# A change to a kernel

A Trainium2 kernel in raw Bass. Each change is traced through the code before it is run; then its result is given, and at the end why.

## The inputs

From the reference program:

~~~python
D_MODEL = 1024
BATCH = 1
SEQ = 256
DEPTH = 2
CTX_LEN = 256
GRID_W = 64
MLA_HEADS = 8
MLA_NOPE = 64
MLA_ROPE = 32
MLA_V = 64
MLA_QK = MLA_NOPE + MLA_ROPE
Q_LORA = 768
KV_LORA = 256
NA_HEADS = 8
NA_DIM = 64
NA_KH = 8
NA_KW = 16
D_FF = 4 * D_MODEL
N_BRANCH = 2
ROPE_BASE = 10000.0
ROPE_PAIRS = MLA_ROPE // 4
EPS = 1e-6
Q_BLOCK = 128
OFF_CQ = N_BRANCH * D_MODEL
OFF_CKV = OFF_CQ + Q_LORA
OFF_KR = OFF_CKV + KV_LORA
OFF_NA = OFF_KR + MLA_ROPE
IN_COLS = OFF_NA + 3 * NA_HEADS * NA_DIM
N_MEM = 256
GROUP_WIDTH = 512
D_MIX = 4 * GROUP_WIDTH
NORM_EPS = 1e-6
RET_HEADS = 4
RET_HEAD_DIM = 128
RET_CHUNK = 128
SSD_HEADS = 8
SSD_HEAD_DIM = 64
SSD_GROUPS = 2
SSD_STATE = 128
SSD_CONV = 4
SSD_CHUNK = 128
SSD_BC = SSD_GROUPS * SSD_STATE
SSD_CONV_DIM = GROUP_WIDTH + 2 * SSD_BC
SSD_NORM_GROUP = GROUP_WIDTH // SSD_GROUPS
DT_MIN = 1e-3
DT_MAX = 1e-1
A_INIT_MIN = 1.0
A_INIT_MAX = 16.0
SB_HEADS = 4
SB_HEAD_DIM = 128
SB_BLOCK = 128
MEM_HEADS = 4
MEM_HEAD_DIM = 128
def setup_inputs(seed=0):
    out = dict(first_inputs(seed))
    for name, value in second_inputs(seed + 1).items():
        if name != "x":
            out[name + "_2"] = value
    return out
def setup_inputs(seed=0):
    import zlib
    import numpy as np
    out = dict(_drawn_inputs(seed))
    spreads = {}
    factors = {'g_qa': 8.0,
     'g_mla_q': 8.0,
     'g_mla_k': 8.0,
     'g_na_q': 8.0,
     'g_na_k': 8.0,
     'rpb': 8.0,
     'pre_norm_g_2': 2.781,
     'post_norm_g_2': 4.782,
     'conv_b_2': 4.294,
     'd_skip_2': 200.0,
     'ssd_norm_g_2': 18.338,
     'mem_norm_g_2': 8.0}
    for name, (base, spread) in spreads.items():
        noise = np.random.default_rng([zlib.crc32(name.encode()), seed]).standard_normal(out[name].shape)
        drawn = base * np.exp(spread * noise) if base else spread * noise
        out[name] = jnp.asarray(drawn.astype(out[name].dtype))
    for name, factor in factors.items():
        out[name] = (out[name] * factor).astype(out[name].dtype)
    return out
~~~

## The kernel

This version passes the check below. Parts that the changes do not touch are left out, as marked.

~~~python
from contextlib import ExitStack
import numpy as np
import concourse.bass as bass
from concourse import mybir
F32 = mybir.dt.float32
ALU = mybir.AluOpType
ACT = mybir.ActivationFunctionType
AXX = mybir.AxisListType.X
P = 128
D, L, T, TC = 1024, 2, 256, 256
KT = D // P
TT = T + TC
# ... lines 13 to 15 left out
FF = 4 * D
EPS = 1e-6
RING, SLOT = 5, 2048
BANKS = 8
W2 = 384
GRID, KW, KH = 64, 16, 8
NEG = -1e30
AHEAD = 3
# ... lines 24 to 29 stand in the diff
GROUP = 3
GT = 8
NG = FF // P // GT
SPLIT = ("g1", "mo", "no", "g2", "out", "ff1", "ff2")
F32R = mybir.dt.float32r
RAW = 3
SMALL, SMALL_RAW, SMALL_HI = 1024, 6, 4
PLAIN2 = ("memk", "memv", "row", "uk", "uv")
SPLIT2 = ("cq", "ckv", "kr", "nq", "nk", "nv", "uq", "dt", "xbc", "rq", "rk", "sq", "sk", "mq", "rv", "sv", "gate", "out2")
PROJ2 = ([t for i in range(4) for t in (("xbc", 2 * i), ("sq", i), ("xbc", 2 * i + 1), (("rv", "sv")[i // 2], i % 2))]
         + [t for i in range(4) for t in (("rq", i), ("sk", i))] + [("dt",)]
         + [t for i in range(4) for t in (("rk", i), ("mq", i))])
C_CQ, C_CKV, C_KR, C_NA = 2 * D, 2 * D + QL, 2 * D + QL + KVL, 2 * D + QL + KVL + ROPE
(O_RQ, O_RK, O_RV, O_RG, O_XBC, O_Z, O_DT, O_SQ, O_SK, O_SV, O_SG, O_MQ, O_MG, _) = np.cumsum(
# ... lines 44 to 130 left out
def weight_chunks():
    chunks, place = [], {}
    for e in weight_entries():
        size = e[4] * len(e[5])
# ... lines 135 to 141 left out
def ring_slots(chunks):
    out, small, held, big, pairs = [], {}, [], {}, {}
    for i, (entries, _) in enumerate(chunks):
        kd = kind(entries[0][0])
        new = not i or (kind(chunks[i - 1][0][0][0]) == 1) != (kd == 1)
        if new and kd == 1:
            big = {a: [small[b][1] for b in (2 * a, 2 * a + 1)] for a in range(RAW)}
            pairs = {0: held, 1: None}
            slot, pair = -1, 1
# ... lines 151 to 154 left out
        if kd == 1:
            slot, pair = (slot + 1) % RAW, 1 - pair
# ... lines 157 to 170 left out
def columns(sizes):
    at, out = 0, {}
# ... lines 173 to 185 left out
def program(nc, dram, numbers):
    chunks, place = weight_chunks()
    ctx = ExitStack()
    with ctx:
        def sb(name, shape):
            return ctx.enter_context(nc.sbuf_tensor(name, shape, F32))
# ... lines 192 to 197 left out
        def signal(name, *key, by=1):
            s = sem(name)
            count[name] += by
            assert (name, *key) not in seen, (name, *key)
            seen[(name, *key)] = count[name]
            return s, by
        def event(name, *key):
            assert not numbers or (name, *key) in numbers, (name, *key)
            return sem(name), numbers.get((name, *key), 1)
        def buffers(ring_name, items):
            rings[ring_name], turn[ring_name], freed[ring_name] = items, 0, [None] * len(items)
        def take(eng, ring_name, key, until):
            s = turn[ring_name] % len(rings[ring_name])
            turn[ring_name] += 1
            if freed[ring_name][s] is not None:
                eng.wait_ge(*event(*freed[ring_name][s]))
            freed[ring_name][s] = until
            seen[("slot", ring_name, key)] = s
            return rings[ring_name][s]
        def chunk_used(i):
            return numbers.get(("chunk_used", i), ("none",))
        def given(ring_name, key):
            return rings[ring_name][numbers.get(("slot", ring_name, key), 0)]
        def bank(key):
            return given("bank", key)
        buffers("bank", [ctx.enter_context(nc.psum_tensor(f"bank{i}", [P, 512], F32)) for i in range(BANKS)])
        ring_at = -(-nc.sbuf_base // 32) * 32
        ring = sb("ring", [P, RING, SLOT])
# ... lines 226 to 232 left out
        sq_all = sb("sq", [P, 4, TT])
# ... lines 234 to 237 left out
        tmp_all = sb("tmp", [P, 4, TT])
# ... lines 239 to 242 left out
        silc = sb("silc", [P, 3, 16])
# ... lines 244 to 252 left out
        c_rows = sb("c_rows", [P, 2, D])
        mod_sum = sb("mod_sum", [P, L, 2, 48])
# ... lines 255 to 281 left out
        def loaded(i):
            return f"small_in{slots[i][1]}" if slots[i][0] > 1 else f"weights_in{slots[i][1]}"
# ... lines 284 to 288 left out
        def p(name, l=None):
            a, b = PARAMS[name]
            n = (b - a) // L if l is not None else b - a
            return par[:, a + (l or 0) * n:a + (l or 0) * n + n]
        def mod(l, s):
            return mod_ctx[:, l, :] if s else p("b_ada", l)
        def c(name):
            return con[:, CONST[name][0]:CONST[name][1]]
        ident, ones, pair, eps, one = c("ident"), c("ones"), c("pair"), c("eps"), c("one")
        cq = lowrank[:, 0:3072].rearrange("p (k t) -> p k t", k=6)
# ... lines 299 to 305 left out
        product = probT[:, :, :, :].rearrange("p a k t -> p a (k t)")
        product1 = prob_all[:, :, :].rearrange("p (a b) t -> p a (b t)", a=2)
        rows1 = lowrank[:, :].rearrange("p (a k) -> p a k", a=2)
        ada = wide[:, :].rearrange("p (j k c) -> p j k c", j=FIRST, k=KT)
        c_diag = lowrank[:, 0:2 * D]
        c_flat = c_rows[:, :, :].rearrange("p s k -> p (s k)")
# ... lines 312 to 319 left out
        at = 2048 + 8 * T
# ... lines 321 to 367 left out
        block = ctx.enter_context(nc.Block())
        @block.tensor
        def _(pe):
            used = {"chunk": -1, "open": set()}
            def next_bank(*key, until):
                return take(pe, "bank", key, until)
            def weights(*key):
# ... lines 375 to 379 left out
                slot = (small if slots[i][0] > 1 else ring)[:, slots[i][1], :]
                return slot[:, off:off + nk * w].rearrange("p (k w) -> p k w", k=nk)
            def split_weights(key):
                i, off, nk, w = place[key]
                if i != used["chunk"]:
                    used["chunk"] = i
                    pe.wait_ge(*event("w_lo", i))
                used["open"].add(i)
                if slots[i][0] == 3:
                    both = small_hi[:, slots[i][3], :], small_lo[:, slots[i][1], :]
                else:
                    both = [w_parts[slots[i][3]][:, a, :] for a in range(2)]
                return [v[:, off:off + nk * w].rearrange("p (k w) -> p k w", k=nk) for v in both]
# ... lines 393 to 404 left out
            def full(ins, *key, more=False):
                ins.then_inc(*signal("psum_full", *key))
                for i in used["open"]:
                    seen[("chunk_used", i)] = ("psum_full", *key)
                if not more:
                    used["open"] = set()
# ... lines 411 to 422 left out
            def sum_squares(name, l, n, w, stationary=ones):
                ps = next_bank("ss", name, l, until=("rs_log", name, l))
                if n > 2:
                    pe.wait_ge(*event("square_used", name, l, n - 3))
                for k in range(max(0, n - 2), n):
                    if k == n - 1 or n <= 2:
                        pe.wait_ge(*event("squared", name, l, k))
                    mm = pe.matmul(ps[:, 0:w], stationary, given("sq", (name, l, k))[:, 0:w],
                                   start=k == max(0, n - 2), stop=k == n - 1)
                full(mm, "ss", name, l)
# ... lines 433 to 485 left out
            def softmax_attention(tiles, until="y_copied", between=None, beyond=None):
                for i in range(len(tiles) + AHEAD):
                    if i < len(tiles):
                        g, u, nk, score, _ = tiles[i]
# ... lines 490 to 495 left out
                    if i >= AHEAD:
                        g, u, nk, _, _ = tiles[i - AHEAD]
                        pe.wait_ge(*event("probs", g, u))
                        ps = next_bank(g, "T", u, until=("probT", g, u))
                        for k in range(nk):
                            mm = pe.transpose(ps[:, P * k:P * k + P], given("prob", (g, u))[:, P * k:P * k + P], ident)
# ... lines 502 to 504 left out
                one_value(tiles[-1], until)
            def one_value(tile, until):
                g, u, _, _, value = tile
                pe.wait_ge(*event("probT", g, u))
# ... lines 509 to 542 stand in the diff
                    if l and k == 6:
                        half_sum("n1", l, 1)
# ... lines 545 to 550 stand in the diff
                    ps = next_bank(name, l, i, until=(copied_by(name, l), name, l, i))
                    full(split_linear(ps[:, 0:TT - c0], (name, l, i), h_hi1[:, :, c0:TT], h_lo1[:, :, c0:TT], None),
                         name, l, i)
                def project_heads(name, c0, behind=None):
                    for i in range(5):
# ... lines 556 to 561 left out
                def project_keys(behind=None):
                    for k in range(KT):
                        pe.wait_ge(*event("h_lo", "n1", l, len(streams(l)) - KT + k))
# ... lines 565 to 709 left out
            for lw in range(L):
# ... lines 711 to 870 left out
                sum_squares("n4", l, KT, T)
                if lw + 1 < L:
                    memory_keys(l + 1, 1)
                    memory_keys(l + 1, 2)
                    memory_values(l + 1, 0, 0)
                    sum_squares("n3", l + 1, KT, T)
                    memory_values(l + 1, 0, 1)
        @block.sync
# ... lines 879 to 892 stand in the diff
                        sp.wait_ge(*event("w_lo", j))
# ... lines 894 to 901 stand in the diff
        @block.gpsimd
        def _(pool):
            for l in range(L):
                pool.wait_ge(*event("psum_full", "mq", l, NH - 1))
                pool.dma_start(bias[:, :, :, :], dram["bias"][l]).then_inc(*signal("bias_in", l, by=16))
                for b in range(ROWS, 48 if l == 0 else 0):
                    if b < ROWS + 2:
                        pool.wait_ge(*event("psum_full", ("na", l), "T", 2 * NH - 1))
                    else:
                        pool.wait_ge(*event("row_used", 0, b - 2))
                    pool.dma_start(prob_all[:, 2 * (b % 2):2 * (b % 2) + 2, :].rearrange("p a t -> p (a t)"),
                                   dram["rows0"][b - ROWS]).then_inc(*signal(f"rows0_in{b % 2}", b, by=16))
                for j in range(ADA if l == 0 else 0):
                    if j == 0:
                        pool.wait_ge(*event("psum_full", "out", l, KT - 1, 1))
                    if j > 1:
                        pool.wait_ge(*event("row_used", 1, 2 * j - 3))
                    pool.dma_start(rows1[:, j % 2, :], dram["rows"][j]).then_inc(*signal(f"rows1_in{j % 2}", j, by=16))
            pool.wait_ge(*event("row_used", 1, 47))
            pool.dma_start(mem, dram["mem"]).then_inc(*signal("mem_in", by=16))
            pool.wait_ge(*event("psum_full", "out", L - 1, KT - 1))
            pool.dma_start(con2, dram["con2"]).then_inc(*signal("con2_in", by=16))
        @block.scalar
        def _(act):
            def rms(name, l, n, rows, w, used):
                r = take(act, "rs", (name, l), used)[0:rows, 0:w]
                act.wait_ge(*event("psum_full", "ss", name, l))
                act.activation(r, bank(("ss", name, l))[0:rows, 0:w], ACT.Ln, bias=eps[0:rows, :], scale=1.0 / n).then_inc(*signal("rs_log", name, l))
                act.wait_ge(*event("rs_log", name, l))
                act.activation(r, r, ACT.Exp, scale=-0.5).then_inc(*signal("rs", name, l))
            def square(name, l, k, n, src, rows=slice(0, P), kr=False):
                until = ("square_used", name, l, k) if k < n - 2 else ("psum_full", "ss", name, l)
                if (name, l, k) in (("n2", 0, KT - 3), ("n1", 1, KT - 3)):
                    until = (*until, 1)
                s = take(act, "sq", (name, l, k), until)
                if kr:
                    act.wait_ge(*event("kr_squared", l))
                    act.activation(s[NOPE:QK, :], krope[NOPE:QK, 1, :], ACT.Copy)
                act.activation(s[rows, 0:src.shape[-1]], src, ACT.Square).then_inc(*signal("squared", name, l, k))
            def half_square(name, l, k, a, done):
                s = take(act, "sq", (name, l, k), ("psum_full", "ss", name, l, 1)) if a == 0 else given("sq", (name, l, k))
                act.wait_ge(*event(*done, k, a))
                act.activation(s[:, cut[a]], x[:, k, cut[a]], ACT.Square).then_inc(*signal("squared", name, l, k, a))
            def half_rms(name, l, a, used):
                r = (take(act, "rs", (name, l), used) if a == 0 else given("rs", (name, l)))[:, cut[a]]
                act.wait_ge(*event("psum_full", "ss", name, l, a))
                act.activation(r, bank(("ss", name, l, a))[:, 0:T], ACT.Ln, bias=eps, scale=1.0 / D).then_inc(*signal("rs_log", name, l, a))
                act.wait_ge(*event("rs_log", name, l, a))
# ... lines 950 to 957 left out
                        half_square(name, l, KT - 1, 1, done)
                    high(k)
                half_rms(name, l, 1, used)
            def copy_values(name, l, i, t, dst, src_key):
# ... lines 962 to 971 stand in the diff
                        g, v, w = tiles[i - AHEAD]
                        act.wait_ge(*event("psum_full", g, "T", v))
                        if i - AHEAD >= 4:
                            last, u, _ = tiles[i - AHEAD - 4]
                            act.wait_ge(*event("psum_full", last, "Y", u // 2))
                        act.activation(probT[:, (v // 2) % 2, 0:w // P, P * (v % 2):P * (v % 2) + P],
                                           bank((g, "T", v))[:, 0:w].rearrange("p (k q) -> p k q", q=P), ACT.Copy).then_inc(*signal("probT", g, v))
                    if i < len(tiles):
                        g, u, w = tiles[i]
                        e = take(act, "prob", (g, u), ("psum_full", g, "T", u))
                        act.wait_ge(*event("neg_max", g, u))
                        act.activation(e[:, 0:w], bank((g, "S", u))[:, 0:w], ACT.Exp, bias=stat[:, u % 4, 0:1],
                                           accum_out=stat[:, u % 4, 1:2]).then_inc(*signal("exp", g, u))
                        if between:
                            between(g, u)
            def logistic(e, before, name, *key):
                act.wait_ge(*event(before, *key))
# ... lines 989 to 993 left out
            def split_weights(key, ahead=2):
                for i in range(split_next["at"], split_end(key, ahead)):
                    kd, slot, _, pair, before = slots[i]
                    split_next["at"] = i + 1
                    if kd not in (1, 3):
                        continue
                    size = chunks[i][1]
                    act.wait_ge(*event(loaded(i), i))
                    for j in before or []:
                        act.wait_ge(*event(*chunk_used(j)))
                    if before is None:
                        act.wait_ge(*event("h_lo", "h", l_now[0], KT - 1))
                    if kd == 3:
                        act.activation(small_hi[:, pair, 0:size], small[:, slot, 0:size], ACT.Copy).then_inc(*signal("w_hi", i))
                        continue
                    act.activation(w_parts[pair][:, 0, 0:size], ring[:, slot, 0:size], ACT.Copy).then_inc(*signal("w_hi", i))
            def split_quarter(i, q):
                _, slot, _, pair, before = slots[i]
                cols = slice(SLOT // 4 * q, SLOT // 4 * q + SLOT // 4)
                if q == 0:
                    split_next["at"] = i + 1
                    act.wait_ge(*event(loaded(i), i))
# ... lines 1016 to 1019 left out
                ins = act.activation(w_parts[pair][:, 0, cols], ring[:, slot, cols], ACT.Copy)
                if q == 3:
                    ins.then_inc(*signal("w_hi", i))
            act.preload_act_table_set("natural_log_exp_and_others")
            act.wait_ge(*event("par_in"))
            act.activation(silc[:, 0, :], p("c"), ACT.Exp, scale=-1.0).then_inc(*signal("c_exp"))
            act.wait_ge(*event("con_in"))
            for l in range(L):
# ... lines 1028 to 1030 left out
                def high_n2(k, a):
                    act.wait_ge(*event("scaled", "n2", l, k, a))
                    if k == 0:
                        act.wait_ge(*event("psum_full", "out", l, KT - 1, a))
                    act.activation(h_parts[:, 0, k, cut[a]], given("raw", ("n2", l, k, a))[:, cut[a]], ACT.Identity,
                                   bias=mod(l, a)[:, 24 + k:25 + k]).then_inc(*signal("h_hi", "n2", l, k, a))
                def norm2():
                    rms("n2", l, D, P, cw, ("scaled", "n2", l, KT - 1))
                    for k in range(KT):
                        act.wait_ge(*event("scaled", "n2", l, k))
                        if k == 0:
                            act.wait_ge(*event("psum_full", "out", l, KT - 1))
                        r = given("raw", ("n2", l, k))
                        for s in ((1, 0) if t0 == 0 else (0,)):
                            cols = slice((1 - s) * TC, (1 - s) * TC + TC)
                            ins = act.activation(h_parts[:, 0, k, cols], r[:, cols], ACT.Identity,
# ... lines 1047 to 1060 stand in the diff
                        square("n1", l, k, KT, x[:, k, :])
                    split_weights(("cq", l, 3), 1)
                def high_h(j):
                    k, _, both = streams(l)[j]
                    if l and j < KT:
                        act.wait_ge(*event("scaled", "n1", l, j))
                        act.activation(h_hi1[:, k, cut[0]], given("raw", ("n1", l, k))[:, cut[0]], ACT.Identity,
                                       bias=mod(l, 0)[:, k:k + 1]).then_inc(*signal("h_hi", "n1", l, j))
                        return
                    act.wait_ge(*event("scaled", "n1", l, j))
                    for s in both:
                        cols = slice((1 - s) * TC, (1 - s) * TC + TC)
                        ins = act.activation(h_hi1[:, k, cols], h[:, k, cols], ACT.Identity, bias=mod(l, s)[:, k:k + 1])
                    ins.then_inc(*signal("h_hi", "n1", l, j))
# ... lines 1075 to 1086 stand in the diff
                    if l and name in ("cq", "nq"):
                        act.wait_ge(*event("psum_full", name, l, i))
                        square(*key, bank((name, l, i))[:, 0:TT - c0])
                        act.activation(heads1[name][:, i, c0:TT], bank((name, l, i))[:, 0:TT - c0],
                                       ACT.Copy).then_inc(*signal("copied1", name, l, i))
                    else:
                        act.wait_ge(*event("copied", name, l, i))
                        square(*key, heads1[name][:, i, c0:TT])
                def head_rms(name, i, c0):
                    rms((name, i), l, ND, P, TT - c0, ("normed", (name, i), l, 0))
                def high_cq(k):
                    act.wait_ge(*event("normed", "cq", l, k))
                    act.activation(cq_hi[k][:, t0:TT], cq[:, k, t0:TT], ACT.Copy).then_inc(*signal("cq_hi", l, k))
# ... lines 1100 to 1109 left out
                def projected_keys(behind=None):
# ... lines 1111 to 1116 left out
                    act.activation(krope[NOPE:QK, 1, :], krope[NOPE:QK, 0, :], ACT.Square).then_inc(*signal("kr_squared", l))
# ... lines 1118 to 1171 left out
                for i in range(2 * KT + 1):
# ... lines 1173 to 1181 left out
                    if i:
                        before = (("g1", "g2")[(i - 1) % 2], l, (i - 1) // 2)
# ... lines 1184 to 1376 left out
        def _(dve):
# ... lines 1378 to 1385 left out
            def add_square(name, l, k, w):
                s, before = (given("sq", (name, l, j))[:, 0:w] for j in (k, k - 1))
                dve.wait_ge(*event("squared", name, l, k))
                if k > 1:
                    dve.wait_ge(*event("square_used", name, l, k - 2))
                else:
                    dve.wait_ge(*event("squared", name, l, 0))
                dve.tensor_tensor(s, s, before, ALU.add).then_inc(*signal("square_used", name, l, k - 1))
# ... lines 1394 to 1399 left out
            def softmax(tiles, y_out, between=None):
                for i in range(len(tiles) + AHEAD + 3):
# ... lines 1402 to 1417 left out
                    if i >= AHEAD + 3 and tiles[i - AHEAD - 3][1] % 2 == 0:
                        g, u, _ = tiles[i - AHEAD - 3]
# ... lines 1420 to 1423 left out
            def split_weights(key, ahead=2):
                for i in range(split_next["at"], split_end(key, ahead)):
                    kd, slot, _, pair, _ = slots[i]
                    split_next["at"] = i + 1
                    if kd not in (1, 3):
                        continue
                    size = chunks[i][1]
                    dve.wait_ge(*event("w_hi", i))
                    if kd == 3:
                        dve.tensor_tensor(small_lo[:, slot, 0:size], small[:, slot, 0:size],
                                          small_hi[:, pair, 0:size].bitcast(F32), ALU.subtract).then_inc(*signal("w_lo", i))
                        continue
                    dve.tensor_tensor(w_parts[pair][:, 1, 0:size], ring[:, slot, 0:size],
                                      w_parts[pair][:, 0, 0:size].bitcast(F32), ALU.subtract).then_inc(*signal("w_lo", i))
            def split_quarter(i, q):
                _, slot, _, pair, _ = slots[i]
# ... lines 1440 to 1443 left out
                ins = dve.tensor_tensor(w_parts[pair][:, 1, cols], ring[:, slot, cols],
                                        w_parts[pair][:, 0, cols].bitcast(F32), ALU.subtract)
                if q == 3:
                    ins.then_inc(*signal("w_lo", i))
# ... lines 1448 to 1453 left out
            then(dve.tensor_scalar(silc[:, 1, :], silc[:, 0, :], 1.0, None, ALU.add))
            then(dve.reciprocal(silc[:, 0, :], silc[:, 1, :]))
            dve.tensor_tensor(silc[:, 2, :], silc[:, 0, :], p("c"), ALU.mult).then_inc(*signal("silu_c"))
            dve.wait_ge(*event("con_in"))
            dve.wait_ge(*event("silu_c"))
            for m in range(16):
                ins = dve.tensor_scalar(c_diag[:, P * m:P * m + P], ident, silc[:, 2, 2 * (m % KT) + m // KT:2 * (m % KT) + m // KT + 1],
                                        None, ALU.mult)
                if m % 4 == 3:
# ... lines 1463 to 1469 stand in the diff
                if l:
                    w = rows1[:, b // 2 % 2, D * (b % 2):D * (b % 2) + D]
                    dve.wait_ge(*event(f"rows1_in{b // 2 % 2}", b // 2))
                elif b >= ROWS:
                    w = prob_all[:, 2 * (b % 2):2 * (b % 2) + 2, :].rearrange("p a t -> p (a t)")
                    dve.wait_ge(*event(f"rows0_in{b % 2}", b))
                else:
                    i = place["row", l, b][0]
# ... lines 1478 to 1491 stand in the diff
                dve.tensor_tensor(mod(l, 1)[:, late], mod_sum[:, l, 1, late], p("b_ada", l)[:, late],
                                  ALU.add).then_inc(*signal("late_mod", l))
# ... lines 1494 to 1502 stand in the diff
                    ins = dve.tensor_tensor(mod(l, s)[:, 2 * j:2 * j + 2], a[:, :, s], p("b_ada", l)[:, 2 * j:2 * j + 2],
                                            ALU.add)
                ins.then_inc(*signal("mod", l, j))
            def memory_gain(l, k, where="memn_h"):
                dve.tensor_scalar(memn[where][:, k, :], mem[:, k, :], p("mem", l - L)[:, k:k + 1], None,
                                  ALU.mult).then_inc(*signal(where, l, k))
            for l in range(L):
                t0 = q0(l)
                cw = TT - t0
                def scale_h(j):
                    k, _, both = streams(l)[j]
                    if l and j < KT:
                        r = take(dve, "raw", ("n1", l, k), ("h_lo", "n1", l, k))
                        dve.scalar_tensor_tensor(r[:, cut[0]], x[:, k, cut[0]], amp[:, 0, k, 0:1], given("rs", ("n1", l))[:, cut[0]],
                                                 ALU.mult, ALU.mult).then_inc(*signal("scaled", "n1", l, j))
                        return
                    for s in both:
                        cols = slice((1 - s) * TC, (1 - s) * TC + TC)
                        ins = dve.scalar_tensor_tensor(h[:, k, cols], x[:, k, cols], amp[:, 0, k, s:s + 1],
                                                       given("rs", ("n1", l))[:, cols], ALU.mult, ALU.mult)
                    ins.then_inc(*signal("scaled", "n1", l, j))
                def low_h(j):
                    k, _, both = streams(l)[j]
                    dve.wait_ge(*event("h_hi", "n1", l, j))
                    if l and j < KT:
                        if j == 0:
                            dve.wait_ge(*event("psum_full", "ff2", l - 1, NG - 1, KT - 1, 1))
                        dve.scalar_tensor_tensor(h_lo1[:, k, cut[0]], given("raw", ("n1", l, k))[:, cut[0]], mod(l, 0)[:, k:k + 1],
                                                 h_hi1[:, k, cut[0]].bitcast(F32), ALU.add,
                                                 ALU.subtract).then_inc(*signal("h_lo", "n1", l, j))
                        return
                    for s in both:
                        cols = slice((1 - s) * TC, (1 - s) * TC + TC)
                        ins = dve.scalar_tensor_tensor(h_lo1[:, k, cols], h[:, k, cols], mod(l, s)[:, k:k + 1],
# ... lines 1537 to 1548 stand in the diff
                    dve.scalar_tensor_tensor(x[:, n, cols], bank((*key, n, a))[:, 0:T], mod(key[1], a)[:, base + n:base + n + 1],
                                             x[:, n, cols], ALU.mult, ALU.add).then_inc(*signal(done, *key[1:], n, a))
                def half_add(norm, nl, a):
                    s, before = (given("sq", (norm, nl, j))[:, cut[a]] for j in (KT - 2, KT - 3))
                    dve.wait_ge(*event("squared", norm, nl, KT - 2, a))
                    dve.wait_ge(*event("square_used", norm, nl, KT - 4))
                    dve.tensor_tensor(s, s, before, ALU.add).then_inc(*signal("square_used", norm, nl, KT - 3, a))
                def closing_norm(base, done, norm, nl, scale, low, ahead, *key):
                    ahead(0)
                    closing_half(base, done, norm, nl, 0, KT - 2, *key)
                    add_square(norm, nl, KT - 3, TT)
# ... lines 1560 to 1578 left out
                def gains(which, g, l):
                    for s in range(2):
                        at = 8 + 24 * which
                        then(dve.scalar_tensor_tensor(amp[:, which, :, s], mod(l, s)[:, at:at + 8], 1.0, p(g, l),
                                                      ALU.add, ALU.mult))
                def ready_modulation():
                    late_modulation(1)
# ... lines 1586 to 1599 stand in the diff
                    closing_norm(40, "x_mlp", "n1", l, scale_h, low_h, lambda i: split_weights(("cq", l, i), 1),
                                 "ff2", l - 1, NG - 1)
                    dve.wait_ge(*event("rs", "n1", l, 1))
                def row_blocks(n):
                    for _ in range(n if l == 0 else 0):
                        row_block(0)
                def projected(name, i, c0):
                    split_weights((name, l, i), 3)
                    if not (l and name in ("cq", "nq")):
                        copy(name, l, i, heads1[name][:, i, c0:TT])
                def scale_head(name, i, c0):
                    gain = gq[:, 2 + l:3 + l] if name == "nq" else p("g_na_k", l)
                    dve.wait_ge(*event("squared", (name, i), l, 0))
# ... lines 1613 to 1646 left out
                def scale_cq():
                    dve.wait_ge(*event(copied_by("cq", l), "cq", l, 5))
# ... lines 1649 to 1738 left out
                for k in range(KT):
                    dve.wait_ge(*event("b_hi", "y", l, k))
                    ins = dve.tensor_tensor(b_parts[:, 1, k, t0:TT], y_heads(k)[:, t0:TT],
# ... lines 1742 to 1754 left out
                        dve.tensor_tensor(yg[:, n, t0:TT], given("tmp", ("g1", l, n))[:, 0:cw], e, ALU.add).then_inc(*signal("yg", l, n))
# ... lines 1756 to 1773 left out
                def residual(n, base, done, *key):
                    dve.wait_ge(*event("psum_full", *key))
                    for s in ((1, 0) if t0 == 0 else (0,)):
                        cols = slice((1 - s) * TC, (1 - s) * TC + TC)
                        ins = dve.scalar_tensor_tensor(
# ... lines 1779 to 1806 left out
                for k in range(KT + 1 if l else 0):
                    if k < KT:
                        r = take(dve, "raw", ("n2", l, k), ("h_lo", "n2", l, k))
                        for s in ((1, 0) if t0 == 0 else (0,)):
                            cols = slice((1 - s) * TC, (1 - s) * TC + TC)
                            ins = dve.scalar_tensor_tensor(
# ... lines 1813 to 1815 left out
                    if k:
# ... lines 1817 to 1819 left out
                        for s in ((1, 0) if t0 == 0 else (0,)):
                            cols = slice((1 - s) * TC, (1 - s) * TC + TC)
                            ins = dve.scalar_tensor_tensor(h_parts[:, 1, v, cols], r[:, cols], mod(l, s)[:, 24 + v:25 + v],
# ... lines 1823 to 2092 left out
def lay_out(a):
# ... lines 2094 to 2102 left out
    chunks, _ = weight_chunks()
    parts = []
    def block(key, src, l, k0, nk, cc):
        v = a[src][l, k0:k0 + P * nk][:, list(cc)]
        if key[0] == "row":
            return v.T.reshape(len(cc) // P, P, P * nk).transpose(1, 0, 2).reshape(P, -1)
        return v.reshape(nk, P, len(cc)).transpose(1, 0, 2).reshape(P, -1)
    for entries, size in chunks:
# ... lines 2111 to 2128 left out
    rows = T // GRID
    q, k = np.arange(T)[:, None], np.arange(T)[None, :]
    qr, qc, kr, kc = q // GRID, q % GRID, k // GRID, k % GRID
    kh = min(KH, rows)
    r_start = np.clip(qr - kh // 2, 0, rows - kh)
    c_start = np.clip(qc - KW // 2, 0, GRID - KW)
    inside = (kr >= r_start) & (kr < r_start + kh) & (kc >= c_start) & (kc < c_start + KW)
    dr = np.clip(kr - qr + KH - 1, 0, 2 * KH - 2)
    dc = np.clip(kc - qc + KW - 1, 0, 2 * KW - 2)
    bias = np.where(inside, a["rpb"][:, :, dr, dc], np.float32(NEG))
    bias = np.ascontiguousarray(bias.reshape(L, NH, 2, P, T).transpose(0, 3, 2, 1, 4)).astype(np.float32)
# ... lines 2140 to 2146 stand in the diff
            "x": feature_major(np.concatenate([a["ctx"][0], a["x"][0]])), **constants()}
def constants():
    i = np.arange(P)
    con = np.zeros((P, NCONST), np.float32)
    put = lambda arr, table, name, v, r=slice(0, P): arr.__setitem__((r, slice(*table[name])), v)
    put(con, CONST, "ident", np.eye(P))
    put(con, CONST, "ones", 1.0)
# ... lines 2154 to 2164 left out
    row = (t // GRID).astype(np.float32)[None, :] * inv[:, None]
# ... lines 2166 to 2185 left out
def kernel(**inputs):
# ... lines 2187 to 2189 left out
    def build(numbers):
        nc = bacc.Bacc("TRN2", target_bir_lowering=False, num_devices=1, dynamic_dma_scratch_size=1024)
        dram = {n: nc.dram_tensor(f"in_{n}", v.shape, F32, kind="ExternalInput").ap() for n, v in arrays.items()}
        dram["out"] = nc.dram_tensor("out_0", (P, KT, T), F32, kind="ExternalOutput").ap()
        return nc, program(nc, dram, numbers)
    _, numbers = build({})
# ... lines 2196 to 2200 left out
~~~

## The check

Each version is built for the chip and then run in the instruction-level simulator with its race detector on. The run must end, and the outputs must be finite and agree with the reference within bounds. A version can fail by a data race, a semaphore race, a deadlock, NaN or inf, wrong values, a read of memory that it has not written, or a refusal by the build. The simulator fills memory that was never written with NaN and refuses most reads of bytes that still belong to an earlier tile.

## Change 1, to the kernel above

~~~diff
--- before.py
+++ after.py
@@ -24,6 +24,7 @@
 GATES = [4, 5, 6, 7, 0, 1, 2, 3] + list(range(8, 16))
 ADA = 24
 FIRST = 8
+COLUMN_CHUNKS, ROW_CHUNKS = (4, 5, 0, 1, 2), (6, 7, 3)
 AFTER = {("cq", 4): 1, ("ckv", 0): 1, ("kr",): 1, ("nq", 1): 1, ("nq", 3): 1, ("nk", 1): 1, ("nk", 3): 1, ("uk", 3): 1,
          }
 ROWS = 2 * FIRST + 8
@@ -509,34 +510,49 @@
                 ps = next_bank(g, "Y", u // 2, until=(until, g, u // 2))
                 full(value(ps, u // 2), g, "Y", u // 2)
             def modulation(l, j):
-                if j < FIRST:
-                    pe.wait_ge(*event(f"ada_in{j % 4}", j))
-                    ps = next_bank("ada", l, j, until=("ada_copied", l, j))
-                    for k in range(KT):
-                        mm = pe.matmul(ps[0:2, 0:256], silc[:, 2, 2 * k:2 * k + 2], ada[:, j, k, :],
-                                       start=k == 0, stop=k == KT - 1)
-                    full(mm, "ada", l, j)
-                if j:
-                    ps = next_bank("adaT", l, j - 1, until=("mod", l, j - 1))
-                    row = given("tmp", ("ada", l, j - 1))
-                    pe.wait_ge(*event("ada_copied", l, j - 1))
-                    for i in range(2):
-                        mm = pe.transpose(ps[:, 2 * i:2 * i + 2], row[0:2, P * i:P * i + P], ident[0:2, 0:2])
-                    full(mm, "adaT", l, j - 1)
+                pe.wait_ge(*event(f"ada_in{j}", j))
+                ps = next_bank("ada", l, j, until=("ada_copied", l, j))
+                for k in range(KT):
+                    mm = pe.matmul(ps[0:2, 0:256], silc[:, 2, 2 * k:2 * k + 2], ada[:, j, k, :],
+                                   start=k == 0, stop=k == KT - 1)
+                full(mm, "ada", l, j)
+            def turn_modulation(l, j):
+                ps = next_bank("adaT", l, j, until=("mod", l, j))
+                row = given("tmp", ("ada", l, j))
+                pe.wait_ge(*event("ada_copied", l, j))
+                for i in range(2):
+                    mm = pe.transpose(ps[:, 2 * i:2 * i + 2], row[0:2, P * i:P * i + P], ident[0:2, 0:2])
+                full(mm, "adaT", l, j)
+            def first_norm():
+                for n in range(4):
+                    ps = next_bank("c_row", n, until=("c_row", n))
+                    pe.wait_ge(*event("c_diag", n))
+                    full(pe.matmul(ps[:, :], ones, c_diag[:, 512 * n:512 * n + 512], start=True, stop=True), "c_row", n)
+                modulation(0, 4)
+                modulation(0, 5)
+                turn_modulation(0, 4)
+                ps = next_bank("ss", "n1", 0, until=("rs_log", "n1", 0))
+                for k in range(4):
+                    pe.wait_ge(*event("squared", "n1", 0, k))
+                    mm = pe.matmul(ps[:, 0:TT], ones, given("sq", ("n1", 0, k))[:, 0:TT], start=k == 0, stop=False)
+                    mm.then_inc(*signal("square_summed", "n1", 0, k))
+                modulation(0, 0)
+                turn_modulation(0, 5)
+                pe.wait_ge(*event("square_used", "n1", 0, 5))
+                pe.matmul(ps[:, 0:TT], ones, given("sq", ("n1", 0, 6))[:, 0:TT], start=False, stop=False)
+                pe.wait_ge(*event("squared", "n1", 0, 7))
+                full(pe.matmul(ps[:, 0:TT], ones, given("sq", ("n1", 0, 7))[:, 0:TT], start=False, stop=True), "ss", "n1", 0)
+                modulation(0, 1)
+                turn_modulation(0, 0)
+                modulation(0, 2)
+                turn_modulation(0, 1)
             pe.wait_ge(*event("con_in"))
             for l in range(L):
                 t0 = q0(l)
                 cw = TT - t0
                 if l == 0:
                     pe.wait_ge(*event("silu_c"))
-                    for j in range(FIRST + 1):
-                        modulation(0, j)
-                if l == 0:
-                    sum_squares("n1", l, KT, TT)
-                for n in range(4 if l == 0 else 0):
-                    ps = next_bank("c_row", n, until=("c_row", n))
-                    pe.wait_ge(*event("c_diag", n))
-                    full(pe.matmul(ps[:, :], ones, c_diag[:, 512 * n:512 * n + 512], start=True, stop=True), "c_row", n)
+                    first_norm()
                 banks = [next_bank("cq", l, i, until=(copied_by("cq", l), "cq", l, i)) for i in range(GROUP)]
                 group_w = [split_weights(("cq", l, i)) for i in range(GROUP)]
                 for k in range(KT):
@@ -545,6 +561,8 @@
                     pe.wait_ge(*event("h_lo", "n1", l, k))
                     last = [split_product(banks[i][:, 0:cw], group_w[i], k, h_hi1[:, k, t0:TT], h_lo1[:, k, t0:TT], KT)
                             for i in range(GROUP)]
+                    if l == 0 and k == 0:
+                        turn_modulation(0, 2)
                 for i in range(GROUP):
                     full(last[i], "cq", l, i, more=i < GROUP - 1)
                 def project(name, i, c0):
@@ -879,14 +897,18 @@
         def _(sp):
             sp.dma_start(par[:, :], dram["par"]).then_inc(*signal("par_in", by=16))
             sp.dma_start(con[:, :], dram["con"]).then_inc(*signal("con_in", by=16))
-            for j in range(FIRST):
-                if j == 3:
-                    sp.dma_start(x[:, :, :], dram["x"]).then_inc(*signal("x_in", by=16))
-                if j > 3:
-                    sp.wait_ge(*event(f"ada_in{j % 4}", j - 4))
-                sp.dma_start(ada[:, j, :, :], dram["ada"][j]).then_inc(*signal(f"ada_in{j % 4}", j, by=16))
-            at = 0
-            for i, (_, size) in enumerate(chunks):
+            def first_chunk(j, after=None):
+                if after is not None:
+                    sp.wait_ge(*event(f"{'ada' if after in COLUMN_CHUNKS else 'rows'}_in{after}", after))
+                name = f"ada_in{j}" if j in COLUMN_CHUNKS else f"rows_in{j}"
+                sp.dma_start(ada[:, j, :, :], dram["ada"][j]).then_inc(*signal(name, j, by=16))
+            def first_x(a, after):
+                sp.wait_ge(*event(f"{'ada' if after in COLUMN_CHUNKS else 'rows'}_in{after}", after))
+                half = slice(KT // 2 * a, KT // 2 * a + KT // 2)
+                sp.dma_start(x[:, half, :], dram["x"][:, half, :]).then_inc(*signal(f"x_in{a}", by=16))
+            at = [0]
+            def weight_chunk(i):
+                size = chunks[i][1]
                 kd, slot, old, _, _ = slots[i]
                 for j in old:
                     if slots[j][0] == 1:
@@ -894,8 +916,22 @@
                     else:
                         sp.wait_ge(*event(*chunk_used(j)))
                 to = small if kd > 1 else ring
-                sp.dma_start(to[:, slot, 0:size], dram["w"][at:at + P * size].rearrange("(p s) -> p s", p=P)).then_inc(*signal(loaded(i), i, by=16))
-                at += P * size
+                sp.dma_start(to[:, slot, 0:size], dram["w"][at[0]:at[0] + P * size].rearrange("(p s) -> p s", p=P)).then_inc(*signal(loaded(i), i, by=16))
+                at[0] += P * size
+            first_chunk(4)
+            first_chunk(6)
+            first_chunk(5, 4)
+            first_chunk(7, 6)
+            first_x(0, 5)
+            first_chunk(0, 5)
+            first_x(1, 7)
+            first_chunk(1, 0)
+            for i in range(GROUP):
+                weight_chunk(i)
+            first_chunk(2, 1)
+            first_chunk(3, 7)
+            for i in range(GROUP, len(chunks)):
+                weight_chunk(i)
             sp.wait_ge(*event("x_out", 2 * L - 1, KT - 1))
             sp.dma_start(dram["out"], x2).then_inc(*signal("result_stored", by=16))
             sp.wait_ge(*event("result_stored"))
@@ -962,10 +998,13 @@
                 act.wait_ge(*event("psum_full", *src_key))
                 act.activation(dst, bank(src_key)[:, 0:dst.shape[-1]], ACT.Copy).then_inc(*signal("v_copied", name, l, i, t))
             def modulation(l, j):
-                if j < FIRST:
-                    row = take(act, "tmp", ("ada", l, j), ("psum_full", "adaT", l, j))
-                    act.wait_ge(*event("psum_full", "ada", l, j))
-                    act.activation(row[0:2, 0:256], bank(("ada", l, j))[0:2, 0:256], ACT.Copy).then_inc(*signal("ada_copied", l, j))
+                row = take(act, "tmp", ("ada", l, j), ("psum_full", "adaT", l, j))
+                act.wait_ge(*event("psum_full", "ada", l, j))
+                act.activation(row[0:2, 0:256], bank(("ada", l, j))[0:2, 0:256], ACT.Copy).then_inc(*signal("ada_copied", l, j))
+            def first_square(k):
+                until = ("square_summed", "n1", 0, k) if k < 4 else ("square_used", "n1", 0, max(k, 5) - 1) if k < 6 else ("psum_full", "ss", "n1", 0)
+                s = take(act, "sq", ("n1", 0, k), until)
+                act.activation(s, x[:, k, :], ACT.Square).then_inc(*signal("squared", "n1", 0, k))
             def softmax(tiles, between=None):
                 for i in range(len(tiles) + AHEAD):
                     if i >= AHEAD:
@@ -1047,14 +1086,21 @@
                                                  bias=mod(l, s)[:, 24 + k:25 + k])
                         ins.then_inc(*signal("h_hi", "n2", l, k))
                 if l == 0:
-                    for j in range(FIRST):
-                        modulation(0, j)
-                        if j == 3:
-                            act.wait_ge(*event("x_in"))
-                        if j > 3:
-                            square("n1", 0, 2 * j - 8, KT, x[:, 2 * j - 8, :])
-                            square("n1", 0, 2 * j - 7, KT, x[:, 2 * j - 7, :])
-                    split_weights(("cq", 0, GROUP), 1)
+                    for n in range(4):
+                        act.wait_ge(*event("psum_full", "c_row", n))
+                        act.activation(c_flat[:, 512 * n:512 * n + 512], bank(("c_row", n))[:, :], ACT.Copy).then_inc(*signal("c_row", n))
+                    modulation(0, 4)
+                    modulation(0, 5)
+                    act.wait_ge(*event("x_in0"))
+                    for k in range(4):
+                        first_square(k)
+                    modulation(0, 0)
+                    act.wait_ge(*event("x_in1"))
+                    for k in range(4, KT):
+                        first_square(k)
+                    rms("n1", l, D, P, TT, ("scaled", "n1", l, KT - 1))
+                    split_weights(("cq", 0, 0), GROUP)
+                    modulation(0, 1)
                 else:
                     for k in range(KT - 2):
                         act.wait_ge(*event("x_mlp", l - 1, NG - 1, k))
@@ -1075,12 +1121,11 @@
                 if l:
                     closing_norm("n1", l, ("x_mlp", l - 1, NG - 1), ("scaled", "n1", l, 2 * KT - 1), high_h)
                 else:
-                    rms("n1", l, D, P, TT, ("scaled", "n1", l, KT - 1))
                     for j in range(KT):
+                        if j == 2:
+                            modulation(0, 2)
+                        act.wait_ge(*(event("mod", 0, j // 2) if j < 6 else event("row_mod", 6)))
                         high_h(j)
-                for n in range(4 if l == 0 else 0):
-                    act.wait_ge(*event("psum_full", "c_row", n))
-                    act.activation(c_flat[:, 512 * n:512 * n + 512], bank(("c_row", n))[:, :], ACT.Copy).then_inc(*signal("c_row", n))
                 def projected(name, i, n, c0):
                     split_weights((name, l, i), 3)
                     key = ((name, i), l, 0, 1) if n == 1 else (name, l, i, n)
@@ -1463,7 +1508,28 @@
                     ins.then_inc(*signal("c_diag", m // 4))
             for i, (name, n) in enumerate((("g_mla_q", QK), ("g_na_q", ND))):
                 then(dve.tensor_scalar(gq[:, 2 * i:2 * i + 2], p(name), float(n) ** -0.5, None, ALU.mult))
-            row_next = [2 * FIRST, 0]
+            row_next, row_last = [2 * FIRST, 0], [None, None]
+            def first_row(b):
+                j = b // 2
+                w = ada[:, j, :, :].rearrange("p k c -> p (k c)")[:, D * (b % 2):D * (b % 2) + D]
+                dve.wait_ge(*event(f"rows_in{j}", j))
+                if row_last[0] is None:
+                    dve.wait_ge(*event("c_row", 3))
+                row_products(0, b, w)
+            def row_products(l, b, w):
+                if row_last[l] is not None:
+                    dve.wait_ge(*event("row_used", l, row_last[l]))
+                row_last[l] = b
+                for s in range(2):
+                    ins = dve.scalar_tensor_tensor((product1 if l else product)[:, s, :], w, 1.0, c_rows[:, s, :], ALU.mult, ALU.mult,
+                                                   accum_out=mod_sum[:, l, s, b:b + 1])
+                ins.then_inc(*signal("row_used", l, b))
+            def row_modulation(b, n):
+                cols = slice(b, b + n)
+                dve.wait_ge(*event("row_used", 0, b + n - 1))
+                for s in (1, 0):
+                    ins = dve.tensor_tensor(mod(0, s)[:, cols], mod_sum[:, 0, s, cols], p("b_ada", 0)[:, cols], ALU.add)
+                ins.then_inc(*signal("row_mod", b))
             def row_block(l):
                 b = row_next[l]
                 row_next[l] = b + 1
@@ -1478,14 +1544,7 @@
                     w = small[:, slots[i][1], :]
                     seen[("chunk_used", i)] = ("row_used", l, b)
                     dve.wait_ge(*event(loaded(i), i))
-                    if b == 2 * FIRST:
-                        dve.wait_ge(*event("c_row", 3))
-                if b > (0 if l else 2 * FIRST):
-                    dve.wait_ge(*event("row_used", l, b - 1))
-                for s in range(2):
-                    ins = dve.scalar_tensor_tensor((product1 if l else product)[:, s, :], w, 1.0, c_rows[:, s, :], ALU.mult, ALU.mult,
-                                                   accum_out=mod_sum[:, l, s, b:b + 1])
-                ins.then_inc(*signal("row_used", l, b))
+                row_products(l, b, w)
             def late_modulation(l):
                 dve.wait_ge(*event("row_used", l, 47))
                 late = slice(0 if l else 2 * FIRST, 48)
@@ -1494,9 +1553,6 @@
                 dve.wait_ge(*event("late_mod", l))
                 then(dve.tensor_tensor(mod(l, 0)[:, late], mod_sum[:, l, 0, late], mod(l, 0)[:, late], ALU.add))
             def modulation(l, j):
-                j -= 1
-                if j < 0:
-                    return
                 a = bank(("adaT", l, j))[:, 0:4].rearrange("p (n s) -> p n s", s=2)
                 dve.wait_ge(*event("psum_full", "adaT", l, j))
                 for s in (1, 0):
@@ -1537,12 +1593,17 @@
                                                        h_hi1[:, k, cols].bitcast(F32), ALU.add, ALU.subtract)
                     ins.then_inc(*signal("h_lo", "n1", l, j))
                 if l == 0:
-                    for j in range(FIRST + 1):
-                        modulation(0, j)
-                        if j > 4:
-                            for k in range(max(1, 2 * j - 10), min(KT - 1, 2 * j - 8)):
-                                add_square("n1", 0, k, TT)
-                    split_weights(("cq", 0, GROUP), 1)
+                    for b in range(12, 15):
+                        first_row(b)
+                    modulation(0, 4)
+                    first_row(15)
+                    row_modulation(12, 4)
+                    for k in (5, 6):
+                        s, before = (given("sq", ("n1", 0, i)) for i in (k, k - 1))
+                        dve.wait_ge(*event("squared", "n1", 0, k))
+                        dve.wait_ge(*(event("squared", "n1", 0, 4) if k == 5 else event("square_used", "n1", 0, 4)))
+                        dve.tensor_tensor(s, s, before, ALU.add).then_inc(*signal("square_used", "n1", 0, k - 1))
+                    modulation(0, 5)
                 def closing_half(base, done, norm, nl, a, n, *key):
                     cols = cut[a]
                     dve.wait_ge(*event("psum_full", *key, n, a))
@@ -1586,14 +1647,28 @@
                     gains(0, "g_attn", 1)
                     gains(1, "g_mlp", 1)
                 if l == 0:
-                    dve.wait_ge(*event("mod", l, FIRST - 1))
+                    dve.wait_ge(*event("mod", l, 5))
+                    dve.wait_ge(*event("row_mod", 12))
                     gains(0, "g_attn", 0)
+                    split_weights(("cq", 0, 0), GROUP)
+                    modulation(0, 0)
                     dve.wait_ge(*event("rs", "n1", l))
                     for j in range(KT + 1):
                         if j < KT:
                             scale_h(j)
+                        if j == 1:
+                            modulation(0, 1)
                         if j:
+                            if j < 7:
+                                dve.wait_ge(*event("mod", 0, (j - 1) // 2))
                             low_h(j - 1)
+                        if j in (4, 5):
+                            first_row(j + 2)
+                        if j == 4:
+                            modulation(0, 2)
+                        if j == 5:
+                            row_modulation(6, 2)
+                            dve.wait_ge(*event("row_mod", 6))
                 else:
                     split_weights(("ff2", l - 1, NG - 1, KT - 1))
                     ready_modulation()
@@ -2140,7 +2215,8 @@
     rows = np.ascontiguousarray(np.stack([
         block(("row",), "w_ada", 1, 0, KT, range(256 * j, 256 * j + 256)) for j in range(ADA)]))
     ada = np.ascontiguousarray(np.stack([
-        a["w_ada"][0][:, 256 * j:256 * j + 256].reshape(KT, P, 256).transpose(1, 0, 2) for j in range(FIRST)]))
+        block(("column",) if j in COLUMN_CHUNKS else ("row",), "w_ada", 0, 0, KT, range(256 * j, 256 * j + 256)).reshape(P, KT, 256)
+        for j in range(FIRST)]))
     rows0 = np.ascontiguousarray(np.stack([
         block(("row",), "w_ada", 0, 0, KT, range(P * b, P * b + P)) for b in range(ROWS, 48)]))
     return {"w": w, "par": par, "rows": rows, "rows0": rows0, "ada": ada, "bias": bias, "mem": feature_major(a["mem_2"][0]),
~~~

### Trace

1. Hunks in order.
- Constants `COLUMN_CHUNKS` and `ROW_CHUNKS`.
- PE: `modulation` is split into matmul and `turn_modulation`; `first_norm` adds `square_summed`; `turn_modulation(0, 2)` sits inside the cq loop.
- SP: new load order, `x` in two halves, semaphores `ada_in0,1,2,4,5`, `rows_in3,6,7`, `x_in0/1`.
- ACT: new order, `first_square`, `modulation(0, 2)` inside the `high_h` loop.
- DVE: `first_row`, `row_products`, `row_modulation`, adds for k = 5 and 6, an interleaved scale/low loop.
- Host: `ada` is laid out per chunk kind.

2. Layout. `modulation` reads `ada[:, j, k, :]`. A key `("column",)` takes `v.reshape(nk, P, len(cc)).transpose(1, 0, 2)`, giving [P, 8, 256] as before. A row key gives 2 blocks of 1024 along the free axis, and `first_row` slices `D * (b % 2)`. Chunk 6 covers columns 12 and 13, chunk 7 covers 14 and 15, chunk 3 covers 6 and 7; column chunks cover 0–5 and 8–11. All 16 early columns are produced once, and `late_modulation` begins at 16. Closed.

3. PSUM banks, 8 in rotation.
- c_row takes 0–3, ada4 takes 4, ada5 takes 5, adaT4 takes 6, ss takes 7.
- ada0 takes 0 (after c_row 0), adaT5 takes 1, ada1 takes 2, adaT0 takes 3, ada2 takes 4 (after `ada_copied` 4), adaT1 takes 5.
- cq takes 6 (after mod 4), 7 (after `rs_log`) and 0 (after `ada_copied` 0); adaT2 takes 1 (after mod 5).

Does a start flag clear another open group? The Trainium skill's PSUM page says `first_mm` clears only the bank it writes. The ss group is alone in bank 7, and adaT2 is in bank 1 while cq holds 6, 7 and 0. Each reuse waits for its reader. Closed.

4. Squares, ring of 4. Squares 0–3 use slots 0–3; squares 4–7 reuse them after `square_summed` 0–3, signalled by the matmul that reads each. DVE forms s5 += s4, then s6 += s5, the latter waiting `square_used` 4. PE adds squares 0–3, then 6 after `square_used` 5, then 7 after `squared` 7. All eight are summed once.

Is slot 1 released early? Square 5's `until` is `square_used` 4 (`max(k, 5) - 1`), yet the add signalling `square_used` 5 still reads it. The next taker comes after `rms("n1", ...)` on ACT. That waits for `psum_full` of ss, which PE reaches only after `square_used` 5. The loose release is covered.

5. `tmp` slots: ada4 0, ada5 1, ada0 2, ada1 3, ada2 back to 0, waiting for `psum_full` of adaT4. PE reads through `given`. Closed.

6. Row scratch and sums. The first `first_row(12)` waits `rows_in6` and `c_row` 3. ACT copies c_row 0–3 in order, so `c_rows` is whole. Later rows wait for the previous `row_used`: 12, 13, 14, 15, 6, 7, then 16 from `row_block` with `row_last[0]` = 7. `row_modulation` waits for the last `row_used` and writes s = 1 before s = 0. That order matters, because `mod(0, 0)` is `p("b_ada", 0)` itself, read for both. `gains` waits mod 5 (second in signalling order after 4) and row_mod 12. Closed.

7. Deadlock trace.
- SP: 4, 6, wait 4, 5, wait 6, 7, wait 5, x0, 0, wait rows 7, x1, wait 0, 1, three weight chunks, wait 1, 2, then 3. These waits depend only on earlier loads; the slots' first uses have no predecessors.
- PE reaches ss after DVE's adds, which need the row loads and adaT4, both earlier.
- ACT then does rms, splits cq 0–2 and copies ada1. DVE's split waits `w_hi` from there, then mod 0.
- PE's turn 1 needs `ada_copied` 1, given by ACT. DVE at j = 1 performs mod 1, then low 0, so PE passes k = 0 and waits at turn 2 for `ada_copied` 2. ACT supplies it at j = 2 after highs 0 and 1, which need mod 0 and scaled 0 and 1, both available.
- DVE at j = 4 waits adaT2, now complete; at j = 5 `low_h(4)` needs ACT's high 4, which needs mod 2, issued at j = 4. High 6 needs row_mod 6, issued at j = 5, before `low_h(6)` at j = 7.

No cycle appears.

8. The sharp place: `turn_modulation(0, 2)` ends with `full(mm, "adaT", l, j)` without `more`. At that point `used["open"]` holds cq chunks 0–2, so `chunk_used` is recorded as `psum_full` of adaT2 and the set is cleared, although cq still reads those weights for k = 1–7. Does someone overwrite them early?
- cq is in `SPLIT2`, so PE reads `small_hi` (4 slots) and `small_lo` (6 slots), not the raw `small`.
- SP refills raw `small` after `chunk_used`. The readers of raw data are ACT and DVE splits, complete before `w_lo`, which PE awaited for all three chunks before the loop. That refill is ordered.
- ACT reuses hi slot 0 for chunk 4, first reached by `projected` for i = 2 with ahead 3, if `split_end` (not printed) is place plus ahead. By then ACT has waited `copied` for cq 0 and 1, which follow those outputs' final matmuls. Slots 1 and 2 come later still.
- DVE rewrites `small_lo` only after the matching `w_hi`.

The record is too early, but other waits hold the writers.

9. `ada` lifetime. Chunk 2 is still read by PE, and chunk 3 by DVE at j = 4 and 5, while h, `h_hi1` and `h_lo1` are being written. Formerly all `ada` reads preceded `rs`. Whether these buffers share `wide` lies in lines left out. Nothing printed shows an overlap, so no fault is established. `product` is probT, whose first attention use is much later.

10. Other points. `x` halves: squares 0–3 follow `x_in0`, 4–7 follow `x_in1`, and DVE's use follows `rs`. Each new DMA semaphore carries a single transfer, so the skill's warning on two DMAs sharing one semaphore is not touched. Operands are two-input fp32 on SBUF; `accum_out` is as before.

11. Weighing: no certain fault was found. The riskiest access is the reuse of cq's split weights after the early `chunk_used`, closed by ACT's `act.wait_ge(*event("copied", name, l, i))` and by the earlier `w_lo` waits. The unseen placement of h against `wide` is the residual risk. The forecast is a pass.

Verdict before the run: it passes the check (chance of passing: 73 in 100).

### Result

The version failed with a data race.

~~~text
RaceCondition: Single-core race (core 0)
WRITE(ring) without proper synchronization with prior op READ(small_lo_61) which is PE instruction #72, but this WRITE is only synchronized with PE instructions through #69. The current op is SDMA packets on HWDGE queue of SP (qSPDynamicHW) engines 0,1,2,3,4,5,6,7,8,9,10,11,12,13,14,15 (#18 on engine 0).
Prior Instruction I-179 :  PE Matmult out=[dt.float32@bank6_set:[[512, 128], [1, 512]]] in=[dt.float32r@h_hi1_56_set+512:[[4096, 128], [1, 512]], dt.float32r@small_lo_61_set+128:[[6144, 128], [1, 128]]] start_tensor_calc=False stop_tensor_calc=False tile_size=(128, 128) tile_position=(0, 0) 
Current Instruction I-13368 :  SP DMACopy wait:S[psum_full]>=15 out=[dt.float32@ring_set:[[10240, 128], [1, 1024]]] in=[dt.float32@in_w_set+786432:[[1024, 128], [1, 1024]]] queue=qSPDynamicHW mode=Copy oob_is_err=True cce_op=AluOpType.bypass single_packet=False ant_dge_precooked=True  update:S[small_in0]+=16
~~~

## Trying a fix

Step 8 finds the early record but wrongly calls the refill ordered. `psum_full` 15 is adaT2's (four c_row, five ada completions with ada2, ss, and adaT4, 5, 0, 1, 2 make 15). SP's `small_in0` refill writes `ring` while PE #72 still reads `small_lo`; the two likely share bytes. The record must wait for cq's own completion, so the transpose must keep the chunks open.

~~~diff
--- before.py
+++ after.py
@@ -523,5 +523,5 @@
                 for i in range(2):
                     mm = pe.transpose(ps[:, 2 * i:2 * i + 2], row[0:2, P * i:P * i + P], ident[0:2, 0:2])
-                full(mm, "adaT", l, j)
+                full(mm, "adaT", l, j, more=True)
             def first_norm():
                 for n in range(4):
~~~

With `more=True` the transpose leaves `used["open"]` intact, and the three cq completions overwrite the early `chunk_used` records; the last clears the set. The earlier transposes run with an empty set, so nothing else changes. SP then waits longer for the refill, but chunks 0 to 2 and `ada` chunks 2 and 3 are issued earlier, so no cycle appears. The unseen overlap of `wide` with h or its parts, now written beside late `ada` reads, remains the main risk. Chance of passing: 77 in 100.

The patched version passed the check.

The pass confirms that keeping the chunks open ends the early refill; it does not test each hunk alone, and the patched version was not run on a chip. That the refilled slot and `small_lo` share bytes rests on the race report, which pairs the write to `ring` with the read of `small_lo`; the lines that place these buffers are left out. The patch cures the fault without excess order: `chunk_used` again follows the cq products, as before the change. It gives up only the premature refill and keeps the transpose inside the loop.

## Why change 1 failed

The deciding rule comes from the code: SP may refill a small slot once `chunk_used` is met, so that mark must follow PE's last read of the chunk. Before the change, all modulation transposes came before cq opened any weights. On a chip nothing holds the DMA back either: the Trainium skill's architecture page says engines synchronise only through semaphores, so cq could use overwritten weights (not run).

The trace in hindsight. Step 8 found the right line and the early record, then closed it wrongly: "PE reads `small_hi` (4 slots) and `small_lo` (6 slots), not the raw `small`." It assumed that `small_lo` and `small` occupy different bytes. Hence "That refill is ordered" and "other waits hold the writers" are false for SP's DMA.

Printed signs spoke against this. `small_lo` is indexed by the raw `slot`, as `small` is, while `small_hi` takes `pair`. SP waits for `w_lo` only when `slots[j][0] == 1`, and for `chunk_used` otherwise. For a split small chunk (kind 3) that wait would be stronger than needed if PE never read the raw slot's bytes. Following the next refill of chunk 0's slot would then have shown the overwrite.

Step 11 repeats the error by resting the pass on the `w_lo` waits, and its `copied` wait is on ACT, which does not hold SP. Step 9's suspicion about `ada` was not reported in the failing run, and the patched version passed with those lines unchanged.

To carry over. When a helper that closes a usage record is moved inside a loop whose operands are still open, list what the record then frees and check every writer that waits on it. Before calling a refilled buffer and the buffer being read distinct, test that against how each is indexed and what the refiller waits for.
